# A change to a kernel

A Trainium2 kernel in raw Bass. Each change is traced through the code before it is run; then its result is given, and at the end why.

## The inputs

From the reference program:

~~~python
D_MODEL = 1024
BATCH = 1
SEQ = 512
DEPTH = 1
DEC_BATCH = 8
DEC_SEQ = 4
PAST_LEN = 4096
PAGE_SIZE = 128
S5_WIDTH = D_MODEL // 2
S5_GROUP = 16
S5_GROUPS = S5_WIDTH // S5_GROUP
S5_STATE = 64
RET_HEADS = 4
RET_DK = D_MODEL // 8
RET_DV = D_MODEL // 8
RET_WIDTH = RET_HEADS * RET_DV
RET_CHUNK = 128
MIX_WIDTH = S5_WIDTH + RET_WIDTH
IN_WIDTH = S5_WIDTH + RET_HEADS * (2 * RET_DK + 2 * RET_DV)
IN_SPLITS = (S5_WIDTH,
             S5_WIDTH + RET_HEADS * RET_DK,
             S5_WIDTH + 2 * RET_HEADS * RET_DK,
             S5_WIDTH + 2 * RET_HEADS * RET_DK + RET_WIDTH)
D_FF = ((8 * D_MODEL // 3 + 255) // 256) * 256
N_MOD = 9
ROPE_BASE = 10000.0
EPS = 1e-6
kernel_name = 'hymba_s5_retnet_macaron_adaln_step'
~~~

The reference program's inputs, by name, type and shape:

~~~text
x_prompt: float32 [1, 512, 1024]
x_sample: float32 [8, 4, 1024]
state_ssm_re: float32 [1, 8, 32, 64]
state_ssm_im: float32 [1, 8, 32, 64]
state_ret: float32 [1, 8, 4, 128, 128]
c_prompt: float32 [1, 1024]
c_sample: float32 [8, 1024]
w_ada: float32 [1, 1024, 9216]
b_ada: float32 [1, 9216]
norm_ffn1: float32 [1, 1024]
ffn1_w_in: float32 [1, 1024, 5632]
ffn1_w_out: float32 [1, 2816, 1024]
norm_mix: float32 [1, 1024]
w_in_mix: float32 [1, 1024, 2560]
s5_lambda_re: float32 [1, 32, 64]
s5_lambda_im: float32 [1, 32, 64]
s5_log_dt: float32 [1, 32]
s5_b_re: float32 [1, 32, 64, 16]
s5_b_im: float32 [1, 32, 64, 16]
s5_c_re: float32 [1, 32, 16, 64]
s5_c_im: float32 [1, 32, 16, 64]
s5_d: float32 [1, 512]
s5_w_glu: float32 [1, 512, 1024]
w_out_mix: float32 [1, 1024, 1024]
norm_ffn2: float32 [1, 1024]
ffn2_w_in: float32 [1, 1024, 5632]
ffn2_w_out: float32 [1, 2816, 1024]
w_ada_final: float32 [1024, 2048]
b_ada_final: float32 [2048]
norm_final: float32 [1024]
~~~

## The kernel

This version passes the check below. Parts that the changes do not touch are left out, as marked.

~~~python
from contextlib import ExitStack, contextmanager
import numpy as np
import concourse.bass as bass
from concourse import mybir
F32, F32R = mybir.dt.float32, mybir.dt.float32r
ALU, ACT = mybir.AluOpType, mybir.ActivationFunctionType
P = 128
D_MODEL, SEQ, DEC_BATCH, DEC_SEQ, PAST_LEN = 1024, 512, 8, 4, 4096
D_FF = ((8 * D_MODEL // 3 + 255) // 256) * 256
EPS = 1e-6
DT = D_MODEL // P
HALVES = 2
HP, HS = SEQ // 2, DEC_BATCH * DEC_SEQ // 2
HALF = HP + HS
NS = DEC_BATCH * DEC_SEQ
TOK = SEQ + NS
# ... lines 17 to 21 left out
CT, NT, SEG = 4, 16, 128
ADA_BLOCKS, ADA_UNITS, ADA_N = 22, 4, 512
MOD_TILES = ADA_BLOCKS * 4
SH1, SC1, G1, SH2, SC2, G2, SH3, SC3, G3, SHF, SCF = range(0, MOD_TILES, DT)
# ... lines 26 to 52 left out
class Steps:
    def __init__(self, eng, sem):
        self.eng, self.sem, self.base, self.k = eng, sem, 0, 0
# ... lines 56 to 60 left out
    def step(self, ins):
        self.mark(ins)
        self.wait()
    @contextmanager
    def loop(self, start, end, per):
        before = self.base + self.k
        with self.eng.Fori(start, end) as i:
            self.base, self.k = (i - start) * per + before, 0
            yield i
            assert self.k == per, (self.k, per)
        self.base, self.k = before + (end - start) * per, 0
def build(nc, a):
    with ExitStack() as ctx:
        def sb(name, shape, dt=F32):
            return ctx.enter_context(nc.sbuf_tensor(name, shape, dt))
        sems = {}
        def sem(name):
            if name not in sems:
                sems[name] = ctx.enter_context(nc.semaphore(name))
            return sems[name]
        x = sb("x", [P, DT, HALVES, HALF])
        h_hi = sb("h_hi", [P, DT, HALVES, HALF], F32R)
# ... lines 83 to 91 left out
        sumsq, root = (sb(n, [P, HALVES, HALF]) for n in ("sumsq", "root"))
        rms = sb("rms", [P, 6])
        hs32 = root[:].rearrange("p h n -> p (h n)")[:, 0:DT * NS].rearrange("p (t h n) -> p t h n", t=DT, h=HALVES)
        gs = [sb(f"gs{s}", [P, HALVES, HS]) for s in range(2)]
        tmp = [sb(f"tmp{s}", [P, HALVES, HALF]) for s in range(2)]
        h32 = [sb(f"h32_{s}", [P, HALVES, HALF]) for s in range(2)]
        s5r, s5lam, s5beta, s5pow = sb("s5r", [P, NT]), sb("s5lam", [P, 2, NT]), sb("s5beta", [P, 2, NT]), sb("s5pow", [P, 2, 8, NT])
        s5t = sb("s5t", [P, 8, NT])
# ... lines 100 to 114 left out
        proj = sb("proj", [P, 20, TOK])
        bus = sb("bus", [P, 2, NT, NS])
        norm_tmp, norm_out = (proj[:, n:n + DT].rearrange("p t (h c) -> p t h c", h=HALVES) for n in (DT, 0))
        sb("hid_rest", [P, 2 * HT * TOK - 20 * TOK - 2 * NT * NS])
        with ExitStack() as e_life:
            et = e_life.enter_context(nc.sbuf_tensor("et", [P, 2, NT, SEG], F32))
        with ExitStack() as late:
            def lsb(name, shape):
                return late.enter_context(nc.sbuf_tensor(name, shape, F32))
# ... lines 124 to 128 left out
        with ExitStack() as life:
            ada_raw = [life.enter_context(nc.sbuf_tensor(f"ada_raw{u}", [P, 2, ADA_N], F32)) for u in range(ADA_UNITS)]
            ada_hi = [life.enter_context(nc.sbuf_tensor(f"ada_hi{u}", [P, 2, ADA_N], F32R)) for u in range(2)]
            ada_lo = [life.enter_context(nc.sbuf_tensor(f"ada_lo{u}", [P, 2, ADA_N], F32R)) for u in range(2)]
        with ExitStack() as life:
            def rsb(name, shape):
                return life.enter_context(nc.sbuf_tensor(name, shape, F32))
# ... lines 136 to 141 left out
        with ExitStack() as life:
            def rsb(name, shape):
                return life.enter_context(nc.sbuf_tensor(name, shape, F32))
            ks = rsb("ks", [P, TOK])
            vt, kt = rsb("vt", [P, 5, DV]), rsb("kt", [P, 5, DK])
            sc = rsb("sc", [P, 10 * P])
            scs = rsb("scs", [NS, NS])
            hc = rsb("hc", [P, HC_N])
            s0, sn = rsb("s0", [P, DEC_BATCH, DV]), rsb("sn", [P, DEC_BATCH, DV])
            qm = rsb("qm", [P, DEC_BATCH, NS])
            on = rsb("on", [P, 5, DV])
# ... lines 153 to 158 stand in the diff
        acc = [ctx.enter_context(nc.psum_tensor(f"acc{s}", [P, 2, 512], F32)) for s in range(2)]
        pn = ctx.enter_context(nc.psum_tensor("pn", [P, 2, 512], F32))
        pa = ctx.enter_context(nc.psum_tensor("pa", [P, 512], F32))
        pt = ctx.enter_context(nc.psum_tensor("pt", [P, 512], F32))
        def prmv(name):
            return prm[:, PRM[name][0]:PRM[name][1]]
# ... lines 165 to 168 left out
        def prompt(t):
            return t[:, :, 0:HP]
        def sample(t):
            return t[:, :, HP:HALF]
# ... lines 173 to 183 left out
            return (acc[0][:, 0, 0:SEQ], acc[0][:, 1, 0:3 * P], acc[1][:, 0, 0:2 * P], acc[0][:, 1, 3 * P:4 * P])[t]
        raw_in = [sem(f"raw_in{s}") for s in range(2)]
        hi_ready = [sem(f"hi_ready{s}") for s in range(2)]
        lo_ready = [sem(f"lo_ready{s}") for s in range(2)]
        acc_ready = [sem(f"acc_ready{s}") for s in range(2)]
        acc_free = [sem(f"acc_free{s}") for s in range(2)]
        ada_in = [sem(f"ada_in{u}") for u in range(ADA_UNITS)]
        ada_hi_ready, ada_lo_ready, ada_used = sem("ada_hi_ready"), sem("ada_lo_ready"), sem("ada_used")
        ada_row_ready, ada_turned, mod_ready = sem("ada_row_ready"), sem("ada_turned"), sem("mod_ready")
        prm_in, x_in, b_in, c_in = sem("prm_in"), sem("x_in"), sem("b_in"), sem("c_in")
# ... lines 194 to 199 stand in the diff
        h_hi_ready = [sem("h_hi_even"), sem("h_hi_odd")]
        h_lo_ready = [sem("h_lo_even"), sem("h_lo_odd")]
        hs_ready, hs_hi_ready, hs_lo_ready, scaled = sem("hs_ready"), sem("hs_hi_ready"), sem("hs_lo_ready"), sem("scaled")
        hid_hi_ready, hid_lo_ready = sem("hid_hi_ready"), sem("hid_lo_ready")
# ... lines 204 to 206 left out
        s5_angle, s5_exp, s5_trig, bbar_ready, bbar_turned, lb_ready = (sem(n) for n in (
            "s5_angle", "s5_exp", "s5_trig", "bbar_ready", "bbar_turned", "lb_ready"))
# ... lines 209 to 229 left out
        def _(sp):
            sp.dma_start(prm[:], a["prm"]).then_inc(prm_in, 16)
            def source(phase):
# ... lines 233 to 235 left out
                if name in ("up", "down"):
                    j = (UP if name == "up" else DOWN).index(phase)
                    return a[f"ffn{1 + j // 2}_{name}"], (j % 2) * n
                return a[name], 2 if phase == PROJ_REST else 0
            def load_unit(phase, i, s, first_use=False):
                src, off = source(phase)
                k = phase[2]
                if not first_use:
# ... lines 244 to 257 stand in the diff
            load_unit(UP[0], 0, 1, first_use=True)
            sp.dma_start(lc[:], a["s5_c"].rearrange("p (t r c) -> p t r c", t=NT, r=2)).then_inc(c_in, 16)
            def load_up(phase, block0, done=0):
                n_ada = 9 if block0 else 0
                if n_ada:
                    if done == 0:
                        load_unit(phase, 0, 0)
                    for u in range(ADA_UNITS):
                        load_ada(block0, u)
                    if done == 0:
                        load_unit(phase, 0, 1)
                    with sp.Fori(1, n_ada) as f:
                        load_unit(phase, f, 0)
                        for u in range(ADA_UNITS):
                            load_ada(f + block0, u)
                        load_unit(phase, f, 1)
                with sp.Fori(n_ada, HT) as f:
# ... lines 275 to 284 left out
            for r in range(2):
                sp.dma_start(flat(tmp[r])[:, 0:NT * 32], a["s5_b"][r]).then_inc(b_in, 16)
# ... lines 287 to 338 left out
        def _(pool):
            st = Steps(pool, pool_step)
            def tt(out, in0, in1, op, moving=False):
                if moving:
                    pool.sem_inc(pool_settled, 1)
                return pool.tensor_tensor(out, in0, in1, op)
            def split_lo(pair, s, k):
                pool.wait_ge(hi_ready[s], pair + 1)
                tt(w_lo[s][:, 0:k], w_raw[s][:, 0:k], w_hi[s][:, 0:k].bitcast(F32), ALU.subtract).then_inc(lo_ready[s], 1)
            def split_pairs(phase, start=0):
                first, n, k = phase
                with pool.Fori(start, n) as i:
                    split_lo(i + first, 0, k)
                    split_lo(i + first, 1, k)
            def norm_lo(j):
                for i in range(DT // 2):
                    pool.wait_ge(h_hi_ready[0], DT // 2 * j + i + 1)
                    tt(prompt(h_lo[:, 2 * i]), prompt(norm_out[:, 2 * i]), prompt(h_hi[:, 2 * i]).bitcast(F32), ALU.subtract)\
                        .then_inc(h_lo_ready[0], 1)
            def normed_phase(j, phase):
                split_lo(phase[0], 0, phase[2])
# ... lines 360 to 370 stand in the diff
            split_pairs(UP[1])
            split_pairs(DOWN[1])
            normed_phase(1, PROJ_U)
            pool.sem_inc(xi_ready, 2)
            def segment(ct, j):
                gi, b = 4 * ct + j, j % 2
                er, ei = et[:, 0, bass.ds(4 * ct, 4), :], et[:, 1, bass.ds(4 * ct, 4), :]
# ... lines 378 to 381 left out
                st.mark(tt(pa_, z[b][:, 0], ei, ALU.mult, moving=True))
                st.step(tt(pb_, z[b][:, 1], er, ALU.mult))
                tt(xc[b][:, 1], pa_, pb_, ALU.add).then_inc(xi_ready, 1)
            def rotate(m, swapped, ct, rotated):
                pool.wait_ge(swapped, ct + 1)
                tile = proj[:, m]
                st.mark(tt(tile, tile, rope[0], ALU.mult, moving=True))
                st.step(tt(swap[:], swap[:], rope[1], ALU.mult))
                tt(tile, tile, swap[:], ALU.add, moving=True).then_inc(rotated, 1)
# ... lines 391 to 414 left out
            def spread_v(h):
# ... lines 416 to 418 left out
                tt(vm[0:NS], vt[0:NS, 4, :].unsqueeze(1).broadcast_to([NS, DEC_BATCH, DV]),
                   hsv(h, "bmask")[0:NS].unsqueeze(2).broadcast_to([NS, DEC_BATCH, DV]), ALU.mult, moving=True).then_inc(vm_ready, 1)
            def head(h, split_g=False, last=False):
# ... lines 422 to 427 left out
                tt(h_lo[:, h + 4], tmp[1][:], h_hi[:, h + 4].bitcast(F32), ALU.subtract, moving=True).then_inc(r_lo_ready, 1)
                if split_g:
                    for m in (2 * h, 2 * h + 1):
                        pool.wait_ge(g_hi_ready, m + 1)
                        for n, part in ((HP, prompt), (HS, sample)):
                            at = 0 if part is prompt else SEQ
# ... lines 434 to 437 left out
            with st.loop(0, HEADS // 2, 1) as h:
                head(h, split_g=True)
            for h in range(HEADS // 2, HEADS):
                head(h, last=(h == HEADS - 1))
# ... lines 442 to 448 left out
        def _(act):
            st = Steps(act, act_step)
            def copy(out, in_, scale=1.0):
                return nc.scalar.activation(out, in_, ACT.Copy, scale=scale)
            def split_hi(pair, s, k, first_use=False):
                act.wait_ge(raw_in[s], 16 * pair + 16)
                if not first_use:
                    act.wait_ge(acc_ready[s], pair)
                copy(w_hi[s][:, 0:k], w_raw[s][:, 0:k]).then_inc(hi_ready[s], 1)
            def ada_split(b, u):
# ... lines 459 to 465 stand in the diff
                    act.wait_ge(ada_turned, b)
                copy(ada_row, pa[0:2 * NC_, :]).then_inc(ada_row_ready, 1)
            act.wait_ge(prm_in, 16)
            act_c = h32[0][:, 0, 0:DT * NC_]
# ... lines 470 to 501 stand in the diff
                return nc.scalar.activation(prompt(out), prompt(in_), ACT.Identity, bias=mod[:, m[1], 0:1], scale=mod[:, m[0], 0:1])
            def norm_hi(j, sc, sh):
# ... lines 504 to 516 stand in the diff
                first = phase[0]
                def hidden(f, ada, first_use=False, k_next=DT, split=False):
                    pair = f + first
                    b = f + block0
                    if not split:
                        split_hi(pair, 1, DT)
                    if ada:
                        ada_split(b, 0)
                        ada_split(b, 1)
                    act.wait_ge(acc_ready[0], pair + 1)
                    if not first_use:
                        act.wait_ge(acc_free[1], pair)
                    nc.scalar.activation(tmp[0][:], acc[0][:, :, 0:HALF], ACT.Silu).then_inc(acc_free[0], 1)
                    split_hi(pair + 1, 0, k_next)
                    if ada:
                        ada_split(b, 2)
                        ada_split(b, 3)
                    act.wait_ge(acc_free[1], pair + 1)
                    copy(hid_hi[:, f], h32[0][:]).then_inc(hid_hi_ready, 1)
                    if ada:
# ... lines 537 to 560 left out
            copy(lb[:], pn[:].rearrange("p r (t n) -> p t r n", t=CT)).then_inc(lb_ready, 1)
# ... lines 562 to 599 left out
            def read_bu(ct, j):
# ... lines 601 to 603 left out
                copy(bu[j % 2][:], pn[:].rearrange("p r (t n) -> p r t n", t=4)).then_inc(bu_ready, 1)
            def channel_tile(ct, k_next, first=False, last=False):
# ... lines 606 to 621 left out
                copy(lcs[:], lc[:, bass.ds(4 * ct, 4)]).then_inc(lcs_staged, 1)
# ... lines 623 to 647 left out
            def copy_vk(h):
                if not (isinstance(h, int) and h == 0):
                    act.wait_ge(scores_ready, h)
                copy(vs, proj[:, 4 * h + 6]).then_inc(vs_ready, 1)
                copy(ks[:], proj[:, 4 * h + 5]).then_inc(ks_ready, 1)
            def read_vt(h):
                act.wait_ge(tv_ready, h + 1)
                copy(vt[:, 0:4], acc[1][:, 1].rearrange("p (t n) -> p t n", t=4)).then_inc(vt_ready, 1)
            def gelu(m):
                nc.scalar.activation(proj[:, m], proj[:, m], ACT.Gelu_apprx_tanh).then_inc(gelu_ready, 1)
# ... lines 658 to 660 left out
                copy(sample(h_hi[:, m]), in_s).then_inc(g_hi_ready, 1)
            def head(h, vt_next=True, vk_next=True):
# ... lines 663 to 667 left out
                copy(h_hi[:, h + 4], tmp[1][:]).then_inc(r_hi_ready, 1)
# ... lines 669 to 679 left out
            def glu_tile(i, k_next):
# ... lines 681 to 685 left out
                nc.scalar.activation(tmp[0][:], acc[0][:, :, 0:HALF], ACT.Sigmoid).then_inc(acc_free[0], 1)
                split_hi(pair + 1, 0, k_next)
                act.wait_ge(acc_free[1], pair + 1)
                copy(glu_hi[:, i], h32[0][:]).then_inc(m_hi_ready, 1)
# ... lines 690 to 694 left out
            with act.Fori(1, OUT[1]) as i:
# ... lines 696 to 706 left out
            for i in range(DT // 2):
                odd = 2 * i + 1
                act.wait_ge(scaled, 5 * 3 + i + 2)
                odd_tile((odd + SCF, odd + SHF), x[:, odd], norm_tmp[:, odd]).then_inc(y_odd, 1)
        @block.vector
        def _(dve):
            st = Steps(dve, dve_step)
            v = nc.vector
# ... lines 715 to 721 stand in the diff
                   prmv("bias")[:, bass.ds(4 * b, 4)].unsqueeze(2).broadcast_to([P, 4, NC_]), ALU.add).then_inc(mod_ready, 1)
            def scale_mod(j, sc, blocks):
                dve.wait_ge(mod_ready, blocks)
                gain = prmv("gain")[:, DT * j:DT * j + DT].unsqueeze(2).broadcast_to([P, DT, NC_])
                st.step(v.scalar_tensor_tensor(out=mod[:, sc:sc + DT, :], in0=mod[:, sc:sc + DT, :], scalar=1.0, in1=gain,
                                               op0=ALU.add, op1=ALU.mult))
# ... lines 728 to 730 left out
            def norm_rstd(j):
# ... lines 732 to 734 left out
                ident = prmv("ident")
                v.scalar_tensor_tensor(out=view4(tmp[0]), in0=rms[:, 0:4].unsqueeze(2).broadcast_to([P, 4, P]), scalar=float(D_MODEL),
                                       in1=ident.unsqueeze(1).broadcast_to([P, 4, P]), op0=ALU.mult, op1=ALU.mult)
                v.scalar_tensor_tensor(out=tmp[1][0:HS, :, 0:HS], in0=rms[0:HS, 4:6].unsqueeze(2).broadcast_to([HS, 2, HS]),
# ... lines 739 to 741 left out
            def norm_samples(out, sc, sh):
                rs = pn[:, :, HP:HALF].unsqueeze(1).broadcast_to([P, DT, HALVES, HS])
                st.step(tt(out, x[:, :, :, HP:HALF], rs, ALU.mult))
                for n, op in ((sc, ALU.mult), (sh, ALU.add)):
                    for h in range(HALVES):
# ... lines 747 to 749 left out
                        if n == sc:
                            st.mark(ins)
                    if n == sc:
                        st.wait()
                return ins
            steps = ((0,), (1,), (2, 3), (4, 5), (6, 7))
            def scaled_tiles(tiles):
                lo, n = tiles[0], len(tiles)
                tt(norm_tmp[:, lo:lo + n, :, 0:HP], x[:, lo:lo + n, :, 0:HP],
                   pn[:, :, 0:HP].unsqueeze(1).broadcast_to([P, n, HALVES, HP]), ALU.mult).then_inc(scaled, 1)
# ... lines 760 to 774 stand in the diff
                        even_tile(j, m, norm_out[:, m], sc, sh).then_inc(tile_ready[0], 1)
                        if m:
                            odd_lo(m - 1)
                        else:
                            norm_samples(hs32, sc, sh).then_inc(hs_ready, 1)
                    else:
                        dve.wait_ge(hs_hi_ready, j + 1)
                        tt(h_lo[:, :, :, HP:HALF], hs32, h_hi[:, :, :, HP:HALF].bitcast(F32), ALU.subtract).then_inc(hs_lo_ready, 1)
                odd_lo(DT - 1)
            def up(phase, block0, before_last=None):
                first = phase[0]
                def hidden(f, ada, turned=None):
                    pair = f + first
                    b = f + block0
                    if ada:
                        ada_lo_split(b, 0)
                        ada_lo_split(b, 1)
                        if not (isinstance(f, int) and f == 0):
                            read_mod(b - 1)
                        ada_lo_split(b, 2)
                        ada_lo_split(b, 3)
# ... lines 796 to 799 left out
                    if not (isinstance(f, int) and f == 0):
                        dve.wait_ge(hid_lo_ready, f + HT * UP.index(phase))
                    tt(h32[0][:], tmp[0][:], acc[1][:, :, 0:HALF], ALU.mult).then_inc(acc_free[1], 1)
                    dve.wait_ge(acc_free[1], pair + 1)
                    dve.wait_ge(hid_hi_ready, f + (HT * UP.index(phase) + 1))
                    tt(hid_lo[:, f], h32[0][:], hid_hi[:, f].bitcast(F32), ALU.subtract).then_inc(hid_lo_ready, 1)
                if block0:
                    hidden(0, True)
                    with dve.Fori(1, 9) as f:
                        hidden(f, True)
                    hidden(9, False, turned=block0 + 8)
                    if before_last:
                        before_last()
                    hidden(10, False)
# ... lines 814 to 820 stand in the diff
                tt(gs[s][:].rearrange("p h (b s) -> p h b s", s=DEC_SEQ), sample4(acc[s]),
                   per_seq(mod[:, m + gate_, 1:NC_]), ALU.mult).then_inc(acc_free[s], 1)
                dve.wait_ge(acc_free[s], pair + 1)
# ... lines 824 to 839 stand in the diff
            tt(c_split[:, :, NC_:2 * NC_], h32[0][:, 0, 0:DT * NC_].rearrange("p (t n) -> p t n", n=NC_),
               c_split[:, :, 0:NC_].bitcast(F32), ALU.subtract).then_inc(c_ready, 1)
            ada_lo_split(0, 0)
            ada_lo_split(0, 1)
            lam = prmv("lam").rearrange("p (a t) -> p a t", a=3)
            dve.wait_ge(s5_exp, 1)
            st.mark(tt(s5t[:, 1], lam[:, 0], s5t[:, 0], ALU.mult))
            st.step(tt(s5t[:, 2], lam[:, 1], s5t[:, 0], ALU.mult))
            magic = 1.5 * 2.0 ** 23
            st.step(v.tensor_scalar(s5t[:, 4], s5t[:, 2], float(1 / (2 * np.pi)), magic, ALU.mult, ALU.add))
            st.step(v.tensor_scalar(s5t[:, 4], s5t[:, 4], magic, None, ALU.subtract))
            for part in TWO_PI:
                st.step(v.scalar_tensor_tensor(out=s5t[:, 2], in0=s5t[:, 4], scalar=-part, in1=s5t[:, 2],
                                               op0=ALU.mult, op1=ALU.add))
            st.step(v.tensor_scalar(s5t[:, 2], s5t[:, 2], PI_LOW, -PI_LOW, ALU.min, ALU.max))
            st.step(v.tensor_scalar(s5t[:, 5], s5t[:, 2], -1.0, None, ALU.mult))
            st.step(tt(s5t[:, 3], s5t[:, 2], s5t[:, 5], ALU.max))
# ... lines 857 to 874 stand in the diff
            pr, pi = s5pow[:, 0], s5pow[:, 1]
            t0, t1, t2, t3 = (s5t[:, n] for n in (4, 5, 6, 7))
            def unit_length(k):
                st.mark(tt(t0, pr[:, k], pr[:, k], ALU.mult))
                st.step(tt(t1, pi[:, k], pi[:, k], ALU.mult))
                st.step(tt(t0, t0, t1, ALU.add))
                st.step(v.tensor_scalar(t0, t0, -0.5, 1.5, ALU.mult, ALU.add))
                st.mark(tt(pr[:, k], pr[:, k], t0, ALU.mult))
                st.step(tt(pi[:, k], pi[:, k], t0, ALU.mult))
            def s5_constants():
                dve.wait_ge(s5_trig, 1)
                for k in range(8):
                    if k:
# ... lines 888 to 890 left out
                        st.mark(tt(pr[:, k], t0, t1, ALU.subtract))
                        st.step(v.tensor_scalar(pi[:, k], t2, 2.0, None, ALU.mult))
                    unit_length(k)
                st.mark(tt(s5lam[:, 0], s5r[:], pr[:, 0], ALU.mult))
                st.step(tt(s5lam[:, 1], s5r[:], pi[:, 0], ALU.mult))
                st.mark(tt(t0, lam[:, 0], lam[:, 0], ALU.mult))
                st.mark(tt(t1, lam[:, 1], lam[:, 1], ALU.mult))
                st.step(v.tensor_scalar(t2, s5lam[:, 0], 1.0, None, ALU.subtract))
                st.step(tt(t0, t0, t1, ALU.add))
                st.step(v.reciprocal(t3, t0))
                st.mark(tt(t0, t2, lam[:, 0], ALU.mult))
                st.step(tt(t1, s5lam[:, 1], lam[:, 1], ALU.mult))
                st.step(tt(t0, t0, t1, ALU.add))
                st.step(tt(s5beta[:, 0], t0, t3, ALU.mult))
                st.mark(tt(t0, s5lam[:, 1], lam[:, 0], ALU.mult))
# ... lines 906 to 912 stand in the diff
            def by_tile(t):
                return flat(t)[:, 0:NT * 32].rearrange("p (t c) -> p t c", t=NT)
            br, bi = by_tile(tmp[0]), by_tile(tmp[1])
            beta_r, beta_i = (s5beta[:, n].unsqueeze(2).broadcast_to([P, NT, 32]) for n in range(2))
            st.mark(tt(by_tile(h32[0]), br, beta_r, ALU.mult))
            st.step(tt(by_tile(root), bi, beta_i, ALU.mult))
            st.mark(tt(by_tile(h32[0]), by_tile(h32[0]), by_tile(root), ALU.subtract))
            st.mark(tt(by_tile(h32[1]), br, beta_i, ALU.mult))
            st.step(tt(by_tile(sumsq), bi, beta_r, ALU.mult))
            tt(by_tile(h32[1]), by_tile(h32[1]), by_tile(sumsq), ALU.add).then_inc(bbar_ready, 1)
            st.mark(v.memset(et[:, 0, :, 0:1], 1.0))
            st.step(v.memset(et[:, 1, :, 0:1], 0.0))
            def table(i):
                for k in range(7):
                    n = 2 ** k
                    er, ei = (et[:, r, bass.ds(4 * i, 4), 0:n] for r in range(2))
                    o_r, o_i = (et[:, r, bass.ds(4 * i, 4), n:2 * n] for r in range(2))
                    qr, qi = (s5pow[:, r, k, bass.ds(4 * i, 4)].unsqueeze(2).broadcast_to([P, 4, n]) for r in range(2))
                    u0, u1, u2, u3 = (view4(t)[:, :, 0:n] for t in (tmp[0], tmp[1], root, sumsq))
# ... lines 932 to 950 left out
            def read_y(ct, j):
                gi = 4 * ct + j
                dve.wait_ge(y_ready, gi + 3)
                v.scalar_tensor_tensor(out=proj[:, ct, SEG * j:SEG * (j + 1)], in0=proj[:, ct, SEG * j:SEG * (j + 1)],
                                       scalar=prm[:, bass.ds(ct + PRM["skip"][0], 1)], in1=pa[:, 0:SEG],
                                       op0=ALU.mult, op1=ALU.add).then_inc(y_used, 1)
            def segment(ct, j):
# ... lines 958 to 980 left out
                tt(xc[b][:, 0], u0, u1, ALU.subtract).then_inc(xr_ready, 1)
# ... lines 982 to 1011 left out
            def operands(h):
# ... lines 1013 to 1021 left out
                v.tensor_copy(vt[0:NS, 4], pn[0:NS, 1, DK:DK + DV]).then_inc(kt_ready, 1)
                dve.wait_ge(scores_ready, h + 1)
                at = 0
# ... lines 1025 to 1029 left out
            def head_normed(h):
                dve.wait_ge(spp_ready, h + 1)
                dve.wait_ge(head_stored, 32 * h + 16)
                v.tensor_copy(sp_out[:], pn[:, 0, 0:DV]).then_inc(sp_ready, 1)
                dve.wait_ge(o_ready, h + 1)
                for t in range(5):
                    rows = P if t < 4 else NS
# ... lines 1037 to 1044 left out
                v.scalar_tensor_tensor(out=sn[:].rearrange("p (c b) v -> p c (b v)", c=2),
                                       in0=s0[:].rearrange("p (c b) v -> p c (b v)", c=2), scalar=hsv(h, "g4"), in1=acc[0][:],
                                       op0=ALU.mult, op1=ALU.add).then_inc(sn_ready, 1)
                dve.wait_ge(hrstd_ready, h + 1)
                for t in range(5):
                    rows = P if t < 4 else NS
# ... lines 1051 to 1053 left out
            def gated(h):
# ... lines 1055 to 1058 left out
                tt(sample(tmp[1]), pn[:, 1, 2 * P:2 * P + NS].rearrange("p (h n) -> p h n", h=2),
                   proj[:, 4 * h + 7, SEQ:TOK].rearrange("p (h n) -> p h n", h=2), ALU.mult).then_inc(m32_ready, 1)
# ... lines 1061 to 1094 left out
            def glu_tile(i, first=False):
# ... lines 1096 to 1100 left out
                tt(h32[0][:], tmp[0][:], acc[1][:, :, 0:HALF], ALU.mult).then_inc(acc_free[1], 1)
                dve.wait_ge(acc_free[1], pair + 1)
                dve.wait_ge(m_hi_ready, i + 1)
                tt(glu_lo[:, i], h32[0][:], glu_hi[:, i].bitcast(F32), ALU.subtract).then_inc(m_lo_ready, 1)
# ... lines 1105 to 1121 left out
        def _(pe):
            mm = nc.tensor.matmul
# ... lines 1124 to 1155 left out
            def ada_unit(b, u):
                pe.wait_ge(ada_lo_ready, 4 * b + (u + 1))
# ... lines 1158 to 1164 left out
            def ada_turn(b):
                pe.wait_ge(ada_row_ready, b + 1)
                if not (isinstance(b, int) and b == 0):
                    pe.wait_ge(mod_ready, b)
                for t in range(4):
                    ins = mm(pt[:, NC_ * t:NC_ * (t + 1)], ada_row[:, P * t:P * (t + 1)], prmv("sel")[0:2 * NC_],
# ... lines 1171 to 1179 left out
                return lambda t: pe.wait_ge(sem_, base + t + 1)
            def mean_square(j):
                pe.wait_ge(sumsq_ready, j + 1)
                for h in range(HALVES):
# ... lines 1184 to 1191 stand in the diff
                    mm(pn[:, h, 0:HP], prmv("mean"), view4(tmp[0])[:, 2 * h:2 * h + 2], start=True, stop=True)
                    ins = mm(pn[:, h, HP:HALF], prmv("mean")[0:HS], tmp[1][0:HS, h, 0:HS], start=True, stop=True)
                ins.then_inc(rstd_ready, 1)
            def up(phase, block0, j=None):
                first, n, k = phase
                def hidden(f, ada, first_use=False, ready=None, turned=None):
                    if ready:
                        both_units(f + first, k, ready, first_use)
                    else:
                        unit(f + first, 0, k, h_hi, h_lo)
                    if ada:
                        if not (isinstance(f, int) and f == 0):
# ... lines 1204 to 1208 left out
                    if not ready:
                        unit(f + first, 1, k, h_hi, h_lo)
# ... lines 1211 to 1220 left out
                else:
                    hidden(0, False, ready=ready)
                    with pe.Fori(1, n) as f:
                        hidden(f, False)
            def down(phase):
# ... lines 1226 to 1228 left out
                with pe.Fori(1, n) as i:
# ... lines 1230 to 1235 left out
                ada_unit(0, u)
            def ada_block(b):
                ada_unit(b, 0)
                ada_unit(b, 1)
# ... lines 1240 to 1249 stand in the diff
            pe.wait_ge(bbar_ready, 1)
            for r in range(2):
                for t in range(CT):
                    ins = nc.tensor.transpose(pn[:, r, P * t:P * (t + 1)], flat(h32[r])[:, P * t:P * (t + 1)], prmv("ident"))
# ... lines 1254 to 1258 left out
            unit(PROJ_U[0] + 1, 0, DT, h_hi, h_lo)
            unit(PROJ_U[0] + 1, 1, DT, h_hi, h_lo)
            pe.sem_inc(y_ready, 2)
            def b_u(ct, j):
                pe.wait_ge(bu_ready, 4 * ct + (j + 1))
                for r in range(2):
                    for t in range(4):
                        ins = mm(pn[:, r, SEG * t:SEG * (t + 1)], lbs[:, r, t], proj[:, ct, SEG * j:SEG * (j + 1)],
# ... lines 1267 to 1322 left out
            def front(h):
# ... lines 1324 to 1326 left out
                nc.tensor.transpose(pn[0:NS, 1, DK:DK + DV], vs[:, SEQ:TOK], ident).then_inc(tv_ready, 1)
# ... lines 1328 to 1332 left out
                nc.tensor.transpose(pn[0:NS, 1, 0:DK], ks[:, SEQ:TOK], ident).then_inc(tk_ready, 1)
# ... lines 1334 to 1339 left out
            def middle(h):
# ... lines 1341 to 1351 left out
                for qt in range(4):
                    for t in range(qt + 1):
                        at = sum(SEQ - P * n for n in range(t)) + P * (qt - t)
                        mm(pt[:, DV * qt:DV * (qt + 1)], sc[:, at:at + P], vt[:, t], start=(t == 0), stop=(t == qt))
                mm(pa[0:NS, 0:DV], scs[:], vt[0:NS, 4], start=False, stop=True).then_inc(o_ready, 1)
# ... lines 1357 to 1361 left out
            def back(h, last=False):
# ... lines 1363 to 1367 left out
                nc.tensor.transpose(pn[:, 1, 2 * P:2 * P + NS], on[0:NS, 4], ident[0:NS, 0:NS]).then_inc(ot_ready, 1)
# ... lines 1369 to 1460 left out
    feeds["ada"] = tiled(wa, (4, 2, P), (ADA_BLOCKS, ADA_N), (3, 0, 2, 1, 4)).reshape(ADA_BLOCKS, 4, P, 2 * ADA_N)
# ... lines 1462 to 1501 left out
    sp = out["ssm_prompt"].reshape(P, 2, NT).transpose(1, 2, 0).reshape(2, 1, 1, 32, 64)
# ... lines 1503 to 1507 left out
~~~

## The check

Each version is built for the chip and then run in the instruction-level simulator with its race detector on. The run must end, and the outputs must be finite and agree with the reference within bounds. A version can fail by a data race, a semaphore race, a deadlock, NaN or inf, wrong values, a read of memory that it has not written, or a refusal by the build. The simulator fills memory that was never written with NaN and refuses most reads of bytes that still belong to an earlier tile.

## Change 1, to the kernel above

~~~diff
--- before.py
+++ after.py
@@ -153,6 +153,11 @@
             sp_out = rsb("sp_out", [P, DV])
             xs_last = rsb("xs_last", [P, 2, NT, DEC_BATCH])
         sb("ada_region", [P, 2 * ADA_UNITS * 2 * ADA_N])
+        def raw_of(b, u):
+            if isinstance(b, int) and b in (1, 2):
+                region = (et[:].rearrange("p r t n -> p (r t n)"), proj[:].rearrange("p t n -> p (t n)"))[b - 1]
+                return region[:, 2 * ADA_N * u:2 * ADA_N * (u + 1)].rearrange("p (k n) -> p k n", k=2)
+            return ada_raw[u][:]
         ada_row = h32[1][0:2 * NC_].rearrange("p h n -> p (h n)")[:, 0:ADA_N]
         rope = [t[:].rearrange("p h n -> p (h n)") for t in (sumsq, root)]
         vs = rope[0]
@@ -194,6 +199,7 @@
         rope_in, h0_in, hc_in, s0_in, hsm_in = sem("rope_in"), sem("h0_in"), sem("hc_in"), sem("s0_in"), sem("hsm_in")
         silu_c, c_hi_ready, c_ready = sem("silu_c"), sem("c_hi_ready"), sem("c_ready")
         sumsq_ready, ms_ready, root_ready = sem("sumsq_ready"), sem("ms_ready"), sem("root_ready")
+        squares = sem("squares")
         scale1_ready = sem("scale1_ready")
         diag_ready, rstd_ready = sem("diag_ready"), sem("rstd_ready")
         tile_ready = [sem("tile_even"), sem("tile_odd")]
@@ -244,14 +250,16 @@
                     sp.wait_ge(lo_ready[s], phase[0] + i)
                 sp.dma_start(w_raw[s][:, 0:k, :],
                              src[i + off, s].rearrange("p (k m) -> p k m", k=k)).then_inc(raw_in[s], 16)
-            def load_ada(b, u, first_use=False):
-                if not first_use:
+            def load_ada(b, u):
+                if not isinstance(b, int) or b > 3:
                     sp.wait_ge(ada_lo_ready, (b - 1) * 4 + u + 1)
-                sp.dma_start(ada_raw[u][:], a["ada"][b, u].rearrange("p (k n) -> p k n", k=2)).then_inc(ada_in[u], 16)
+                elif b == 3:
+                    sp.wait_ge(ada_lo_ready, u + 1)
+                sp.dma_start(raw_of(b, u), a["ada"][b, u].rearrange("p (k n) -> p k n", k=2)).then_inc(ada_in[u], 16)
             for u in range(ADA_UNITS):
-                load_ada(0, u, first_use=True)
+                load_ada(0, u)
             sp.dma_start(x[:], a["x"].rearrange("p (t h n) -> p t h n", t=DT, h=2)).then_inc(x_in, 16)
-            with sp.Fori(1, 4) as b:
+            for b in range(1, 4):
                 for u in range(ADA_UNITS):
                     load_ada(b, u)
             load_unit(UP[0], 0, 0, first_use=True)
@@ -360,11 +368,11 @@
                 split_lo(phase[0], 1, phase[2])
                 norm_lo(j)
                 split_pairs(phase, 1)
-            pool.wait_ge(x_in, 16)
-            st.step(pool.memset(sumsq[:], 0.0))
-            with st.loop(0, DT, 2) as m:
-                st.step(tt(root[:], x[:, m], x[:, m], ALU.mult, moving=True))
-                st.step(tt(sumsq[:], sumsq[:], root[:], ALU.add))
+            pool.wait_ge(squares, 2)
+            st.step(tt(sumsq[:], norm_tmp[:, 0], norm_tmp[:, 1], ALU.add))
+            for m in range(2, DT):
+                pool.wait_ge(squares, m + 1)
+                st.step(tt(sumsq[:], sumsq[:], norm_tmp[:, m], ALU.add))
             pool.sem_inc(sumsq_ready, 1)
             normed_phase(0, UP[0])
             split_pairs(DOWN[0])
@@ -459,7 +467,7 @@
                 act.wait_ge(ada_in[u], 16 * b + 16)
                 if not (isinstance(b, int) and b == 0 and u < 2):
                     act.wait_ge(ada_used, 4 * b + (u - 1))
-                copy(ada_hi[u % 2][:], ada_raw[u][:]).then_inc(ada_hi_ready, 1)
+                copy(ada_hi[u % 2][:], raw_of(b, u)).then_inc(ada_hi_ready, 1)
             def ada_read(b):
                 act.wait_ge(ada_used, 4 * b + 4)
                 if not (isinstance(b, int) and b == 0):
@@ -470,32 +478,36 @@
             nc.scalar.activation(act_c, prmv("c"), ACT.Silu).then_inc(silu_c, 1)
             act.wait_ge(silu_c, 1)
             copy(c_split[:, :, 0:NC_], act_c.rearrange("p (t n) -> p t n", n=NC_)).then_inc(c_hi_ready, 1)
-            for u in range(2):
-                ada_split(0, u)
             lam = prmv("lam").rearrange("p (a t) -> p a t", a=3)
-            nc.scalar.activation(s5t[:, 0], lam[:, 2], ACT.Exp).then_inc(s5_exp, 1)
-            for u in range(2, 4):
-                ada_split(0, u)
-            ada_read(0)
-            act.wait_ge(s5_angle, 1)
-            nc.scalar.activation(s5r[:], s5t[:, 1], ACT.Exp)
-            nc.scalar.activation(s5pow[:, 1, 0], s5t[:, 2], ACT.Sin)
-            nc.scalar.activation(s5pow[:, 0, 0], s5t[:, 3], ACT.Sin).then_inc(s5_trig, 1)
+            def s5_step_sizes():
+                nc.scalar.activation(s5t[:, 0], lam[:, 2], ACT.Exp).then_inc(s5_exp, 1)
+            def s5_trig_values():
+                act.wait_ge(s5_angle, 1)
+                nc.scalar.activation(s5r[:], s5t[:, 1], ACT.Exp)
+                nc.scalar.activation(s5pow[:, 1, 0], s5t[:, 2], ACT.Sin)
+                nc.scalar.activation(s5pow[:, 0, 0], s5t[:, 3], ACT.Sin).then_inc(s5_trig, 1)
             def norm_root(j):
                 if j == 0:
                     nc.scalar.activation(hrstd[:, 0], eps_t[:], ACT.Sqrt)
                 act.wait_ge(ms_ready, j + 1)
                 nc.scalar.activation(rms[:, 0:4], pn[:, 0, HALF:HALF + 4], ACT.Sqrt, bias=eps_t[:])
                 nc.scalar.activation(rms[0:HS, 4:6], pn[0:HS, 0, HALF + 4:HALF + 6], ACT.Sqrt, bias=eps_t[0:HS]).then_inc(root_ready, 1)
-            def ada_block(b):
-                for u in range(4):
+            for b in range(4):
+                for u in range(ADA_UNITS):
                     ada_split(b, u)
-                ada_read(b)
-            with act.Fori(1, 3) as b:
-                ada_block(b)
+                    if u == 0 and b:
+                        ada_read(b - 1)
+                    if (b, u) == (0, 1):
+                        s5_step_sizes()
+                if b == 0:
+                    s5_trig_values()
+                if b in (1, 2):
+                    act.wait_ge(x_in, 16)
+                    for m in range(4 * b - 4, 4 * b):
+                        nc.scalar.activation(norm_tmp[:, m], x[:, m], ACT.Square).then_inc(squares, 1)
             act.wait_ge(eps_ready, 1)
             norm_root(0)
-            ada_block(3)
+            ada_read(3)
             split_hi(UP[0][0], 0, DT, first_use=True)
             split_hi(UP[0][0], 1, DT, first_use=True)
             def odd_tile(m, out, in_):
@@ -504,13 +516,17 @@
                 for i in range(DT // 2):
                     done = DT // 2 * j + i + 1
                     even, odd = 2 * i, 2 * i + 1
+                    def even_hi():
+                        act.wait_ge(tile_ready[0], done)
+                        copy(prompt(h_hi[:, even]), prompt(norm_out[:, even])).then_inc(h_hi_ready[0], 1)
+                    if i == 0:
+                        even_hi()
+                        act.wait_ge(hs_ready, j + 1)
+                        copy(h_hi[:, :, :, HP:HALF], hs32).then_inc(hs_hi_ready, 1)
                     act.wait_ge(scaled, 5 * j + i + 2)
                     odd_tile((odd + sc, odd + sh), norm_out[:, odd], norm_tmp[:, odd]).then_inc(tile_ready[1], 1)
-                    act.wait_ge(tile_ready[0], done)
-                    copy(prompt(h_hi[:, even]), prompt(norm_out[:, even])).then_inc(h_hi_ready[0], 1)
-                    if i == 0:
-                        act.wait_ge(hs_ready, j + 1)
-                        copy(h_hi[:, :, :, HP:HALF], hs32).then_inc(hs_hi_ready, 1)
+                    if i:
+                        even_hi()
                     act.wait_ge(tile_ready[1], done)
                     copy(prompt(h_hi[:, odd]), prompt(norm_out[:, odd])).then_inc(h_hi_ready[1], 1)
             def up(phase, block0, normed=False):
@@ -715,7 +731,7 @@
             tt = v.tensor_tensor
             def ada_lo_split(b, u):
                 dve.wait_ge(ada_hi_ready, 4 * b + (u + 1))
-                tt(ada_lo[u % 2][:], ada_raw[u][:], ada_hi[u % 2][:].bitcast(F32), ALU.subtract).then_inc(ada_lo_ready, 1)
+                tt(ada_lo[u % 2][:], raw_of(b, u), ada_hi[u % 2][:].bitcast(F32), ALU.subtract).then_inc(ada_lo_ready, 1)
             def read_mod(b):
                 dve.wait_ge(ada_turned, b + 1)
                 tt(mod[:, bass.ds(4 * b, 4), :], pt[:, 0:4 * NC_].rearrange("p (t n) -> p t n", n=NC_),
@@ -760,15 +776,15 @@
             def even_tile(j, m, out, sc, sh):
                 dve.wait_ge(scaled, 5 * j + (1, 3, 4, 5)[m // 2])
                 return v.tensor_scalar(prompt(out), prompt(norm_tmp[:, m]), mod[:, m + sc, 0:1], mod[:, m + sh, 0:1], ALU.mult, ALU.add)
-            def norm(j, sc, sh, scaled_before=False):
+            def norm(j, sc, sh, scaled_before=0):
                 if not scaled_before:
                     norm_rstd(j)
                 def odd_lo(m):
                     dve.wait_ge(h_hi_ready[1], DT // 2 * j + m // 2 + 1)
                     tt(prompt(h_lo[:, m]), prompt(norm_out[:, m]), prompt(h_hi[:, m]).bitcast(F32), ALU.subtract)\
                         .then_inc(h_lo_ready[1], 1)
-                for tiles in steps:
-                    if not scaled_before:
+                for n, tiles in enumerate(steps):
+                    if n >= scaled_before:
                         scaled_tiles(tiles)
                     m = tiles[0]
                     if m % 2 == 0:
@@ -814,7 +830,7 @@
                 else:
                     with dve.Fori(0, HT) as f:
                         hidden(f, False)
-            def residual(pair, s, m, gate_, square):
+            def residual(pair, s, m, gate_, square, last=False):
                 dve.wait_ge(acc_ready[s], pair + 1)
                 st.mark(v.scalar_tensor_tensor(out=prompt(x[:, m]), in0=prompt(acc[s]), scalar=mod[:, m + gate_, 0:1],
                                                in1=prompt(x[:, m]), op0=ALU.mult, op1=ALU.add))
@@ -824,16 +840,20 @@
                 st.step(tt(sample(x[:, m]), sample(x[:, m]), gs[s][:], ALU.add))
                 if square:
                     st.step(tt(tmp[s][:], x[:, m], x[:, m], ALU.mult))
-                    st.step(tt(sumsq[:], sumsq[:], tmp[s][:], ALU.add))
+                    if not last:
+                        st.step(tt(sumsq[:], sumsq[:], tmp[s][:], ALU.add))
             def residuals(phase, gate_, square, extra=None, extra_steps=0):
                 if square:
                     st.step(v.memset(sumsq[:], 0.0))
-                with st.loop(0, 4, (8 if square else 4) + extra_steps) as i:
+                n = phase[1] - 1 if square else phase[1]
+                with st.loop(0, n, (8 if square else 4) + extra_steps) as i:
                     if extra:
                         extra(i)
                     for s in range(2):
                         residual(i + phase[0], s, 2 * i + s, gate_, square)
                 if square:
+                    for s in range(2):
+                        residual(n + phase[0], s, 2 * n + s, gate_, square, last=(s == 1))
                     dve.sem_inc(sumsq_ready, 1)
             v.memset(eps_t[:], EPS).then_inc(eps_ready, 1)
             dve.wait_ge(c_hi_ready, 1)
@@ -857,18 +877,13 @@
             v.tensor_scalar(s5t[:, 3], s5t[:, 3], -1.0, float(np.pi / 2), ALU.mult, ALU.add).then_inc(s5_angle, 1)
             ada_lo_split(0, 2)
             ada_lo_split(0, 3)
-            def ada_block(b):
-                ada_lo_split(b, 0)
-                ada_lo_split(b, 1)
+            for b in range(1, 4):
+                for u in range(ADA_UNITS):
+                    ada_lo_split(b, u)
                 read_mod(b - 1)
-                ada_lo_split(b, 2)
-                ada_lo_split(b, 3)
-            with dve.Fori(1, 3) as b:
-                ada_block(b)
             norm_rstd(0)
-            for tiles in steps:
+            for tiles in steps[:2]:
                 scaled_tiles(tiles)
-            ada_block(3)
             read_mod(3)
             scale_mod(0, SC1, 4)
             dve.sem_inc(scale1_ready, 1)
@@ -906,7 +921,7 @@
                 st.step(tt(t1, t2, lam[:, 1], ALU.mult))
                 st.step(tt(t0, t0, t1, ALU.subtract))
                 st.step(tt(s5beta[:, 1], t0, t3, ALU.mult))
-            norm(0, SC1, SH1, scaled_before=True)
+            norm(0, SC1, SH1, scaled_before=2)
             up(UP[0], 4, before_last=s5_constants)
             halve_gate(G1, 13)
             dve.wait_ge(b_in, 32)
@@ -1184,8 +1199,10 @@
                     for c in range(3):
                         cols = slice(P * c, min(P * (c + 1), HALF))
                         rows, at = (P, 2 * h + c) if c < 2 else (HS, 4 + h)
-                        ins = mm(pn[0:rows, 0, HALF + at:HALF + at + 1], sumsq[:, h, cols], prmv("mean")[:, 0:1],
-                                 start=True, stop=True)
+                        parts = [sumsq] if j == 0 else [sumsq, tmp[1]]
+                        for n, part in enumerate(parts):
+                            ins = mm(pn[0:rows, 0, HALF + at:HALF + at + 1], part[:, h, cols], prmv("mean")[:, 0:1],
+                                     start=(n == 0), stop=(n == len(parts) - 1))
                 ins.then_inc(ms_ready, 1)
                 pe.wait_ge(diag_ready, j + 1)
                 for h in range(HALVES):
@@ -1240,10 +1257,9 @@
                 ada_turn(b - 1)
                 ada_unit(b, 2)
                 ada_unit(b, 3)
-            with pe.Fori(1, 3) as b:
+            for b in range(1, 4):
                 ada_block(b)
             mean_square(0)
-            ada_block(3)
             ada_turn(3)
             up(UP[0], 4, j=0)
             down(DOWN[0])
~~~

### Trace

Step 1. Inventory in diff order.
- `raw_of(b, u)`: block 1 goes to `et`, block 2 to `proj`, the rest to `ada_raw[u]`.
- New semaphore `squares`.
- `load_ada`: no wait for blocks 0 to 2, `u + 1` for block 3, the old wait above; the loop is unrolled. Semaphore `ada_in[u]`.
- Pool: sum of squares from `norm_tmp`; `root`, the memset and the loop go.
- ACT: reads `raw_of`, reorders the S5 functions and `ada_read`, writes squares into `norm_tmp`; `norm_hi` reordered.
- DVE: `ada_lo_split` reads `raw_of`; `norm` takes a count; the last pair of `residuals` is peeled, its last square left in `tmp[1]`; block loop unrolled.
- PE: `mean_square` accumulates `sumsq` and `tmp[1]` for j > 0; block loop unrolled, `mean_square(0)` after block 3.

Step 2. Sizes of the new raw places. A unit is 2 x 512 = 1024 floats, a block 4096. `et` holds 2 x 16 x 128 = 4096 floats per partition, so units 0 to 3 fill it exactly. `proj` holds 20 x 544 = 10880; block 2 takes floats 0 to 4095. `norm_tmp` is `proj[:, 8:16]`, from float 4352, so the squares do not touch block 2. `norm_out` (floats 0 to 4351) does overlap it.

Step 3. Can `norm_out` be written while block 2 is still being read? DVE's `even_tile` follows `read_mod(3)`, which waits for `ada_turned` 4. ACT's odd tile follows `ada_split(3, u)`, whose wait `ada_used >= 4 * b + (u - 1)` reaches 14 and so covers all block 2 units on PE, which themselves waited for `ada_lo_ready`. The reads come first.

Step 4. Does `et` share bytes with `ada_raw`? Both are taken in stacks that close, and lines 124 to 128 between them are left out. The passing code writes `et` by memset before UP[1], whose blocks 13 to 21 still stream through `ada_raw`; that would be spoiled by shared bytes. Separate places are therefore indicated, though the deciding allocation is unseen. No verdict rests on it.

Step 5. `load_ada` by hand for u = 0.
- b = 0: an int, `b > 3` false, `b == 3` false; the DMA goes out at once with `.then_inc(ada_in[u], 16)`.
- b = 1 and b = 2: the same, no wait, into `et` and `proj`.
- b = 3: `sp.wait_ge(ada_lo_ready, u + 1)`, that is 1, after DVE has read `ada_raw[0]` of block 0. ACT's read precedes that through `ada_hi_ready`.
- b = 4: wait 13, block 3 unit 0. The loop form keeps `(b - 1) * 4 + u + 1`.

So the destination bytes are guarded against early overwriting.

Step 6. Are the arrivals told apart? ACT waits `act.wait_ge(ada_in[u], 16 * b + 16)`. Before the change, the load of block b + 1 in unit u waited for `ada_lo_ready` of block b, which follows ACT's wait for the full count; only one DMA per `ada_in[u]` was in flight. Now the loads of blocks 0, 1 and 2 for unit 0 are issued on SP with nothing waited for between them, and all three add to `ada_in[0]`, up to 48.

The Trainium skill's DMA page says that a DMA's 16 counts come from up to 16 engines that finish independently, that completion is not FIFO per issuing engine, and that two DMAs in flight on one semaphore let a wait for 16(k+1) pass before DMA k has landed. With real numbers: block 0 has posted 14 of 16 and block 1 has posted 2; the sum is 16, ACT passes its wait and copies `ada_raw[0]` while two engines' shares are missing. The wait for 32 can likewise be met by 14 from block 1, 16 from block 0 and 2 from block 2.

Step 7. Does something else order these DMAs? Between the block 0 loads and the block 1 loads stands only the `x` DMA, without a wait. The same queue does not order completion by the same page. The printed neighbours keep the rule: `raw_in[s]` is reused only after `lo_ready[s]`, and `b_in`, which takes two DMAs, is waited for at 32, the total of both. The waits on `ada_in[u]` at 16 and 32 are partial sums of three outstanding DMAs. This is a semaphore race, present for each of the four units.

Step 8. Remaining: squares. ACT waits `x_in` 16, writes `norm_tmp[:, 0..3]` in b = 1 and 4..7 in b = 2, one `squares` count each. Pool waits 2, then 3 up to 8, all increments from one engine in order. `sumsq` is wholly written by the first add, so the removed memset is not missed. DVE overwrites `norm_tmp` only after `norm_rstd`, which depends on `sumsq_ready`, raised after Pool's last step wait. The dropped `moving=True` takes away `pool_settled` increments; no printed line waits on it.

Step 9. Deadlock? ACT's `ada_split(1, 0)` needs `ada_used` 3, then `ada_read(0)` needs 4; PE has both from block 0. DVE's `ada_lo_split(b, 3)` needs PE's `ada_unit(b, 1)`, which comes before `ada_turn(b - 1)`; that needs `mod_ready` b - 1, supplied by `read_mod(b - 2)` a block earlier. ACT then goes to `norm_root(0)` after block 3 and to `ada_read(3)`; PE does `mean_square(0)`, then `ada_turn(3)`. The orders agree.

Step 10. `norm_hi`: ACT's first even tile, then `hs_ready`, which DVE raises in step n = 0, then `scaled` 2, which DVE raises before its own wait for `hs_hi_ready`. No cycle. With `scaled_before=2` DVE emits groups 2 to 4 inside `norm`, so the five counts per norm are kept.

Step 11. Residuals: 3 loop trips of 8 steps, then the peeled pair with 8 and 7 steps in plain integers. The last square stays in `tmp[1]` and a step wait precedes `sumsq_ready`. In `mean_square` each column starts with `sumsq` and stops with `tmp[1]`; finished columns are not added to again. The diagonal overwrites `tmp[1]` only after the roots, hence after these matmuls.

Step 12. Weighing. The buffers and the cross-engine order hold where printed; the prefetch three blocks deep on one semaphore per unit does not. It is met at the first `ada_in[0] >= 16`, before any arithmetic could differ. A stale read would follow from it, but the ambiguous wait itself is what a race detector should name first. The forecast is a semaphore race; the reservation is a detector that treats one queue's DMAs as finishing in order.

Verdict before the run: it fails with a semaphore race (chance of passing: 17 in 100).

### Result

The version failed with a semaphore race.

~~~text
SemaphoreRace: Activation (I-1109) waits for semaphore $110 ada_in0 >= 16, which can be met by SP (I-53) (incremented it to 16) and also by SP (I-62) (incremented it to 48): on hardware the wait may pass after either.
~~~

## Trying a fix

Step 6 found this fault. The message's `ada_in0 >= 16` is the wait in `ada_split(0, 0)`; SP's I-53 and I-62, reaching 16 and 48, are its unit 0 loads. Blocks 1 and 2 need semaphores of their own, fully waited for, which keeps the prefetch.

~~~diff
--- before.py
+++ after.py
@@ -201,4 +201,7 @@
         sumsq_ready, ms_ready, root_ready = sem("sumsq_ready"), sem("ms_ready"), sem("root_ready")
         squares = sem("squares")
+        ada_block_in = [sem(f"ada_block_in{b}") for b in (1, 2)]
+        def early(b):
+            return isinstance(b, int) and b in (1, 2)
         scale1_ready = sem("scale1_ready")
         diag_ready, rstd_ready = sem("diag_ready"), sem("rstd_ready")
@@ -256,5 +259,6 @@
                 elif b == 3:
                     sp.wait_ge(ada_lo_ready, u + 1)
-                sp.dma_start(raw_of(b, u), a["ada"][b, u].rearrange("p (k n) -> p k n", k=2)).then_inc(ada_in[u], 16)
+                arrived = ada_block_in[b - 1] if early(b) else ada_in[u]
+                sp.dma_start(raw_of(b, u), a["ada"][b, u].rearrange("p (k n) -> p k n", k=2)).then_inc(arrived, 16)
             for u in range(ADA_UNITS):
                 load_ada(0, u)
@@ -465,5 +469,10 @@
                 copy(w_hi[s][:, 0:k], w_raw[s][:, 0:k]).then_inc(hi_ready[s], 1)
             def ada_split(b, u):
-                act.wait_ge(ada_in[u], 16 * b + 16)
+                if early(b):
+                    act.wait_ge(ada_block_in[b - 1], 16 * ADA_UNITS)
+                elif isinstance(b, int) and b == 0:
+                    act.wait_ge(ada_in[u], 16)
+                else:
+                    act.wait_ge(ada_in[u], (b - 1) * 16)
                 if not (isinstance(b, int) and b == 0 and u < 2):
                     act.wait_ge(ada_used, 4 * b + (u - 1))
~~~

Each early block's wait for 64 is the total of its four DMAs. On `ada_in[u]`, block 3 reaches 32 and block 4 reaches 48, matching `(b - 1) * 16`; the `ada_lo_ready` wait orders each later load after ACT's preceding wait. The new risks are two more semaphores and a later fault, likely in left-out allocation around `et` or in the reordered norm. The printed orders agree, so a pass is more likely than not. Chance of passing: 77 in 100.

The patched version passed the check.

The run confirms that whole-block waits at 64 and the shifted `ada_in[u]` counts pass the check; the patched version was not run on a chip. The patch cures the fault and keeps the three-block prefetch. It orders somewhat more than needed: ACT's split of unit 0 in blocks 1 and 2 waits for all four units, though it reads only unit 0. No hunk was tested alone.

## Why change 1 failed

The deciding rule is on the Trainium skill's DMA page: each engine used adds its count independently, and each in-flight slot needs its own semaphore. A wait for the total of all that are in flight also serves, since it leaves no increment uncounted. In the kernel before, `sp.wait_ge(ada_lo_ready, (b - 1) * 4 + u + 1)` kept one DMA per `ada_in[u]` in flight. The fault is real on the chip: ACT could copy a partly landed `ada_raw[0]`.

The trace in hindsight. Step 6 decided it, with the right cause; step 7 closed the escape through queue order.

Step 11 is false in "the peeled pair with 8 and 7 steps": each `residual` with `square` makes 4 counts (one `mark`, three `step`), and the last omits one, so the pair makes 4 and 3, 7 in all. Nothing depends on it.

Step 4 rested on left-out lines and an inference about `et`, as it said. The patched version keeps `raw_of`, the squares, the reordered `norm_hi` and the peeled residuals and passes, so those doubts are settled for the simulator only. The trace named no second fault, and the run showed none.

To carry over. To carry over, when a change removes the wait that paced DMAs onto a reused semaphore, count how many can be in flight on it with nothing waited for between them: a wait on a partial total of these then needs a semaphore that the others do not raise, or a wait that paces them again, and without either a shared one is safe when awaited at the total of all of them.
